# A change to a kernel

A Trainium2 kernel in Tile. Each change is traced through the code before it is run; then its result is given, and at the end why.

## The inputs

From the reference program:

~~~python
D_MODEL = 1024
BATCH = 1
SEQ = 1024
DEPTH = 2
DEC_BATCH = 1
DEC_SEQ = 32
PAST_LEN = 1024
CHUNK = 64
PLE_DIM = 256
N_MIXERS = 2
N_SSD = (DEPTH + 1) // 2
N_MLA = DEPTH // 2
EPS = 1e-6
SSD_D_INNER = 2 * D_MODEL
SSD_HEAD_DIM = 64
SSD_HEADS = SSD_D_INNER // SSD_HEAD_DIM
SSD_GROUPS = 8
SSD_HPG = SSD_HEADS // SSD_GROUPS
SSD_STATE = 128
SSD_CONV_W = 4
SSD_CONV_DIM = SSD_D_INNER + 2 * SSD_GROUPS * SSD_STATE
SSD_IN = SSD_D_INNER + SSD_CONV_DIM + SSD_HEADS
SSD_CHUNK = CHUNK
MLA_HEADS = 16
MLA_NOPE = 64
MLA_ROPE = 32
MLA_V = 64
MLA_Q_LORA = 384
MLA_KV_LORA = 256
MLA_QK = MLA_NOPE + MLA_ROPE
MLA_WIDTH = MLA_HEADS * MLA_V
MLA_IN = MLA_Q_LORA + MLA_KV_LORA + MLA_ROPE + MLA_WIDTH
ROPE_BASE = 10000.0
Q_BLOCK = 128
kernel_name = "hybrid_ssd_mla_streaming_step"
F32 = jnp.float32
~~~

The reference program's inputs, by name, type and shape:

~~~text
x_prompt: float32 [1, 1024, 1024]
x_sample: float32 [1, 32, 1024]
cache_conv: float32 [1, 1, 3, 4096]
state_ssm: float32 [1, 1, 32, 64, 128]
cache_kv_latent: float32 [1, 1, 1024, 256]
cache_k_rope: float32 [1, 1, 1024, 32]
p_prompt: float32 [2, 1, 1024, 256]
p_sample: float32 [2, 1, 32, 256]
ln_w: float32 [2, 1024]
ssd_in_w: float32 [1, 1024, 6176]
ssd_conv_w: float32 [1, 4, 4096]
ssd_conv_b: float32 [1, 4096]
ssd_dt_bias: float32 [1, 32]
ssd_A_log: float32 [1, 32]
ssd_D: float32 [1, 32]
ssd_norm_w: float32 [1, 2048]
ssd_out_w: float32 [1, 2048, 1024]
mla_in_w: float32 [1, 1024, 1696]
mla_q_a_norm: float32 [1, 384]
mla_q_b_w: float32 [1, 384, 1536]
mla_kv_a_norm: float32 [1, 256]
mla_kv_b_w: float32 [1, 256, 2048]
mla_q_nope_norm: float32 [1, 64]
mla_q_rope_norm: float32 [1, 32]
mla_k_nope_norm: float32 [1, 64]
mla_k_rope_norm: float32 [1, 32]
mla_out_w: float32 [1, 1024, 1024]
ple_up_w: float32 [2, 256, 1024]
ple_norm_w: float32 [2, 1024]
ple_gate_w: float32 [2, 1024, 1024]
~~~

## The kernel

This version passes the check below. Parts that the changes do not touch are left out, as marked.

~~~python
import itertools
import math
from contextlib import ExitStack
import numpy as np
import concourse.bass as bass
import concourse.tile as tile
from concourse import mybir
F32 = mybir.dt.float32
F32R = mybir.dt.float32r
AF = mybir.ActivationFunctionType
ALU = mybir.AluOpType
AX = mybir.AxisListType
EPS = 1e-6
# ... lines 14 to 20 stand in the diff
T = 1056
HB = [(0, 528), (528, 528)]
SCALE = 96.0 ** -0.5
def _pv_layout():
    off, table = 0, {}
    for name, n in (
        ("lnw0", 8), ("lnw1", 8), ("plen0", 8), ("plen1", 8), ("cw", 128), ("cb", 32),
        ("cache", 96), ("D", 16), ("snw", 16), ("qan", 3), ("kvan", 2), ("qn", 1), ("qr", 1),
        ("qrs", 1), ("kn", 1), ("krn", 1), ("krs", 1), ("dtb", 1), ("alog", 1),
    ):
        table[name] = (off, n)
        off += n
    return table, off
PV, NPV = _pv_layout()
def layout(inp):
# ... lines 36 to 38 left out
    x = np.zeros((T1, 1024), np.float32)
    x[:1024] = g["x_prompt"][0]
    x[SMP1:] = g["x_sample"][0]
    A["xT"] = f(x.T.reshape(8, P, T1).transpose(1, 0, 2))
    inw = g["ssd_in_w"][0].reshape(8, P, 6176)
    cols = []
    for gr in range(8):
        cols += [4096 + 128 * gr, 5120 + 128 * gr, 2048 + 256 * gr, 2048 + 256 * gr + 128, 256 * gr, 256 * gr + 128]
    A["inW"] = f(np.stack([inw[:, :, c : c + P].transpose(1, 0, 2) for c in cols]))
    A["dtW"] = f(inw[:, :, 6144:].transpose(1, 0, 2))
    pv = np.zeros((P, NPV), np.float32)
    def put(name, a):
        o, n = PV[name]
        a = np.asarray(a)
        pv[: a.shape[0], o : o + n] = a.reshape(a.shape[0], n)
# ... lines 54 to 58 left out
    put("cw", g["ssd_conv_w"][0].reshape(4, 32, P).transpose(2, 1, 0))
    put("cb", col(g["ssd_conv_b"][0]))
    put("cache", g["cache_conv"][0, 0].reshape(3, 32, P).transpose(2, 1, 0))
    put("D", col(np.repeat(g["ssd_D"][0], 64)))
    put("snw", col(g["ssd_norm_w"][0]))
# ... lines 64 to 102 left out
    ident = np.eye(P, dtype=np.float32)
    tri = np.triu(np.ones((P, P), np.float32))
# ... lines 105 to 127 left out
    A["cst"] = f(np.stack([ident, tri], 1))
# ... lines 129 to 139 left out
    def tile(self, *a, tag, **kw):
        return self.tags.get(tag, self.rest).tile(*a, tag=tag, **kw)
class Ctx:
    whb = None
    def store(self, dst, src):
        self.nc.sync.dma_start(dst, src)
def bc_last(ap, n):
    return ap.unsqueeze(len(ap.shape)).to_broadcast(list(ap.shape) + [n])
def bc_mid(ap, n):
    return ap.unsqueeze(1).to_broadcast([ap.shape[0], n, ap.shape[1]])
# ... lines 150 to 160 stand in the diff
    raw = wp.tile([P, nk, m], F32, tag="wraw", name="wraw")
    nc.sync.dma_start(raw, src)
    if scale is not None:
        nc.gpsimd.tensor_tensor(raw, raw, bc_last(scale, m), op=ALU.mult)
    wh = wp.tile([P, nk, m], F32R, tag="wh", name="wh", bufs=c.whb)
    wl = wp.tile([P, nk, m], F32R, tag="wl", name="wl", bufs=c.whb)
    if eng_h:
        eng_h.tensor_copy(wh, raw)
    else:
        nc.scalar.activation(wh, raw, AF.Copy)
    nc.gpsimd.tensor_tensor(wl, raw, wh.bitcast(F32), op=ALU.subtract)
    return wh, wl
def gemm(c, ps, w, acts, sl, m=P, first=True, last=True):
    wh, wl = w
    n = len(acts)
    for k, (ah, al) in enumerate(acts):
        a, b = ah[:, sl], al[:, sl]
        for i, (ww, aa) in enumerate(((wh, a), (wh, b), (wl, a))):
            c.nc.tensor.matmul(ps, ww[:, k, :m], aa, start=first and k == 0 and i == 0, stop=last and k == n - 1 and i == 2)
def split(c, h, l, x, eng_h=None, eng_l=None):
    nc = c.nc
    (eng_h or (lambda o, i: nc.scalar.activation(o, i, AF.Copy)))(h, x)
    (eng_l or nc.vector).tensor_tensor(l, x, h.bitcast(F32), op=ALU.subtract)
def pvc(c, name, i=0, n=1, rows=P):
    o, _ = PV[name]
    return c.pv[:rows, o + i : o + i + n]
def up_product(c, i, piece, raw, tiles, ps_tile, evac, nb=1):
# ... lines 188 to 190 left out
    for k in range(2):
        x = raw()[:, :n]
        nc.sync.dma_start(x, I[f"pT{i}"][:, k, o : o + n])
        h, l = tiles()[:, :n], tiles()[:, :n]
        split(c, h, l, x)
        acts.append((h, l))
# ... lines 197 to 199 left out
    for m in range(8):
# ... lines 201 to 205 left out
        for a in range(na):
            ps = ps_tile()
            gemm(c, ps[:, :w_], w, acts, slice(w_ * a, w_ * a + w_))
            nc.scalar.activation(u[:, w_ * a : w_ * a + w_], ps[:, :w_], AF.Copy)
        c.store(c.u_d[i][m][:, o : o + n], u[:, :n])
        yield
def ones_sum(c, ps, h, l):
    c.nc.tensor.matmul(ps, c.ones_r, h, start=True, stop=False)
    c.nc.tensor.matmul(ps, c.ones_r, l, start=False, stop=True)
def phase_ssd(c, ctx):
    nc, tc, I, O = c.nc, c.tc, c.I, c.O
    es = ExitStack()
# ... lines 218 to 227 stand in the diff
            hh.append(hnp.tile([P, TILES1[j][1]], F32R, tag=f"hh{j}", name=f"hh{j}_{k}", bufs=8))
            hl.append(hnp.tile([P, TILES1[j][1]], F32R, tag=f"hl{j}", name=f"hl{j}_{k}", bufs=8))
        hn.append((hh, hl))
# ... lines 231 to 237 stand in the diff
        for j, (o, n) in enumerate(TILES1):
            xt = xp.tile([P, 8, n], F32, tag=f"xt{j}", name=f"xt{j}", bufs=1)
            for q in range(4):
                nc.sync.dma_start(xt[:, 2 * q : 2 * q + 2, :], I["xT"][:, 2 * q : 2 * q + 2, o : o + n])
# ... lines 242 to 248 stand in the diff
                if j and q % 2:
                    nc.gpsimd.tensor_tensor(sq[1], xt[:, 2 * q + 1], xt[:, 2 * q + 1], op=ALU.mult)
                elif j == 0:
                    nc.vector.tensor_tensor(sq[1], xt[:, 2 * q + 1], xt[:, 2 * q + 1], op=ALU.mult)
                else:
                    nc.scalar.activation(sq[1], xt[:, 2 * q + 1], AF.Square)
                nc.vector.tensor_tensor(sq[0], sq[0], sq[1], op=ALU.add)
                nc.tensor.matmul(ps[:, :n], c.ones, sq[0], start=q == 0, stop=q == 3)
            r = xp.tile([P, n], F32, tag="r", name=f"r{j}")
            rsqrt(nc, c, r, ps[:, :n], 1.0 / 1024, c.eps)
            if j == 0:
                busy(r, 2)
            for k in range(8):
                hf = xp.tile([P, n], F32, tag="hf", name=f"hf{j}_{k}", bufs=3)
                nc.vector.scalar_tensor_tensor(hf, xt[:, k], pvc(c, "lnw0", k), r, op0=ALU.mult, op1=ALU.mult)
                hh, hl = hn[j][0][k], hn[j][1][k]
                nc.scalar.activation(hh, hf, AF.Copy)
                (nc.vector if k % 4 == 1 else nc.gpsimd).tensor_tensor(hl, hf, hh.bitcast(F32), op=ALU.subtract)
    def mblock(*blocks, ws=None):
        ws = ws or [load_weight(c, wsrc, 8, m) for wsrc, m, _ in blocks]
        for j, (o, n) in enumerate(TILES1):
            for w, (_, m, evac) in zip(ws, blocks):
                ps = mm.tile([P, 512], F32, tag="mm", name="mm")
                acts = list(zip(hn[j][0], hn[j][1]))
                gemm(c, ps[:m, :n], w, acts, slice(0, n), m)
                evac(j, o, n, ps[:m, :n])
    def raw_block(wsrc, *with_, ws=None):
        raw = kp.tile([P, 3 + T1], F32, tag="raw", name="raw", bufs=RAWB)
        def ev(j, o, n, ps):
            nc.scalar.activation(raw[:, 3 + o : 3 + o + n], ps, AF.Copy)
        mblock(*with_, (wsrc, P, ev), ws=ws)
        return raw
    tokT = kp.tile([P, 9, 96], F32, name="tokT")
    cd_all = kp.tile([P, 32, 9], F32, name="cd_all")
# ... lines 283 to 285 left out
    acs_d = c.dp.tile([32, T1], F32, name="acs_d")
    ea_d = c.dp.tile([32, T1], F32, name="ea_d")
    cd_d = c.dp.tile([32, 9], F32, name="cd_d")
    with tc.tile_pool(name="dt", bufs=1) as dp:
        def t(name):
            return dp.tile([32, T1], F32, name=name, tag=name)
        xr = t("xr")
        first = raw_block(I["inW"][0], (I["dtW"], 32, lambda j, o, n, ps: nc.scalar.activation(
            xr[:, o : o + n], ps, AF.Identity, bias=pvc(c, "dtb", rows=32))), ws=early)
        e, w, w2, pp = t("e"), t("w"), t("w2"), t("pp")
        nc.scalar.activation(e, xr, AF.Abs)
        nc.scalar.activation(e, e, AF.Exp, scale=-1.0)
        nc.vector.tensor_scalar(w, e, 2.0, None, op0=ALU.add)
# ... lines 299 to 302 left out
        for d in (15, 13, 11, 9, 7, 5, 3):
            nc.vector.scalar_tensor_tensor(pp, pp, 1.0 / d, w2, op0=ALU.add, op1=ALU.mult)
        nc.vector.scalar_tensor_tensor(pp, pp, 1.0, w, op0=ALU.add, op1=ALU.mult)
        nc.vector.tensor_scalar(xr, xr, 0.0, None, op0=ALU.max)
        stk = dp.tile([96, T1], F32, name="stk", tag="stk")
        dtv = stk[0:32]
        nc.vector.scalar_tensor_tensor(dtv, pp, 2.0, xr, op0=ALU.mult, op1=ALU.add)
        aneg = dp.tile([32, 1], F32, name="aneg", tag="aneg")
        nc.scalar.activation(aneg, pvc(c, "alog", rows=32), AF.Exp)
# ... lines 312 to 316 left out
        nc.gpsimd.memset(msk[:, SMP1 : SMP1 + 1], 0.0)
        acs = t("acs")
        nc.vector.tensor_tensor_scan(acs, msk, w, 0.0, op0=ALU.mult, op1=ALU.add)
        nc.gpsimd.dma_start(acs_d, acs)
        nc.scalar.activation(e, acs, AF.Exp)
        nc.gpsimd.dma_start(ea_d, e)
        cdt = dp.tile([32, 9], F32, name="cdt", tag="cdt")
        nc.vector.tensor_copy(cdt[:, 0:8], e[:, 127:1024:128])
        nc.vector.tensor_copy(cdt[:, 8:9], e[:, T1 - 1 : T1])
        nc.gpsimd.dma_start(cd_d, cdt)
        nc.gpsimd.dma_start(cd_all, cd_d.partition_broadcast(P))
        nc.vector.tensor_copy(stk[32:64], acs)
        w3 = w2
        nc.vector.tensor_tensor(
            w3[:, 0:1024].rearrange("p (a b) -> p a b", b=128),
            bc_last(acs[:, 127:1024:128], 128),
            acs[:, 0:1024].rearrange("p (a b) -> p a b", b=128), op=ALU.subtract)
        nc.vector.tensor_tensor(w3[:, SMP1:], acs[:, T1 - 1 : T1].to_broadcast([32, 32]), acs[:, SMP1:], op=ALU.subtract)
        nc.vector.memset(w3[:, 1024:SMP1], 0.0)
        nc.scalar.activation(w3, w3, AF.Exp)
# ... lines 337 to 343 stand in the diff
    def conv_block(wsrc, b, raw=None):
        raw = raw or raw_block(wsrc)
        nc.gpsimd.memset(raw[:, 0:3], 0.0)
        nc.gpsimd.tensor_copy(raw[:, SMP1 : SMP1 + 3], pvc(c, "cache", 3 * b, 3))
        nc.gpsimd.tensor_copy(conv_c[:, b, 0], raw[:, 1024:1027])
        nc.gpsimd.tensor_copy(conv_c[:, b, 1], raw[:, T1 : T1 + 3])
        xh = kp.tile([P, T1], F32, tag="cx", name="cx", bufs=6)
# ... lines 351 to 461 stand in the diff
        Ss[g]["C"] = conv_block(I["inW"][6 * g + 1], 24 + g)
    def x_block(g, b):
        Ss[g].setdefault("x", []).append(conv_block(I["inW"][6 * g + 2 + b], 2 * g + b))
    G = c.ngroups
    bc_blocks(0)
    x_block(0, 0)
    x_block(0, 1)
    for g in range(G):
        scan_group(g, Ss[g])
        if g + 1 < G:
            bc_blocks(g + 1)
        if g:
            gate(g - 1, 0, Ss[g - 1])
            gate(g - 1, 1, Ss[g - 1])
        if g + 1 < G:
            x_block(g + 1, 0)
# ... lines 478 to 485 stand in the diff
            up = up_product(c, 0, (0, T), lambda: kp.tile([P, T1], F32, tag="cx", name="upr", bufs=6),
                            lambda: kp.tile([P, 3 + T1], F32R, tag="raw", name="upx", bufs=RAWB),
                            lambda: mm.tile([P, 512], F32, tag="mm", name="mm"),
# ... lines 489 to 496 stand in the diff
def pair(ap, n=264):
    return ap.rearrange("p (a n) -> p a n", a=2)
def mm2(c, name):
    return c.ps.tile([P, 2, 512], F32, tag="mm2", name=name, bufs=3)
def gemm2(c, ps, w, acts, kofs=0, nk=None, m=P, first=True, last=True):
    for a in range(2):
        gemm(c, ps[:m, a, :264], w, acts, slice(264 * a, 264 * a + 264), m, first, last)
def sumsq(c, pool, x, acc, first):
    nc = c.nc
    if first:
        nc.scalar.activation(acc, x, AF.Square)
    else:
        sq = pool.tile([P, 528], F32, tag="sq", name="sq", bufs=2)
        nc.scalar.activation(sq, x, AF.Square)
        nc.gpsimd.tensor_tensor(acc, acc, sq, op=ALU.add)
def norm_r(c, pool, acc, n, tag):
    nc = c.nc
    ps = c.ps.tile([P, 2, 512], F32, tag="n2", name="n2", bufs=1)
# ... lines 515 to 517 left out
    rsqrt(nc, c, pair(r), ps[:, :, :264], 1.0 / n, c.eps)
    return r
def op_tile(pools, low):
    pool, bufs = pools[0 if low else 1]
    return pool.tile([P, 528], F32R, tag="yhl", name="yhl", bufs=bufs)
def phase_out(c, src_d, W, nkb, res, hpool, tmp, ypool, pool, first, early):
    nc = c.nc
    hs, rs = [], []
    for hf, (o, n) in enumerate(HB):
        acts = []
        for k in range(nkb):
            raw = pool.tile([P, 528], F32, tag="yraw", name="yraw", bufs=RAWY)
            nc.sync.dma_start(raw, src_d[k][:, o : o + n])
            yh, yl = (op_tile(ypool, (hf * nkb + k) % 16 < 8) for _ in range(2))
            split(c, yh, yl, raw)
            acts.append((yh, yl))
# ... lines 534 to 547 left out
        for m in range(8):
# ... lines 549 to 555 left out
            xr = pool.tile([P, 528], F32, tag="xres", name="xres", bufs=2)
            nc.sync.dma_start(xr, res[m][:, o : o + n])
            h = pool.tile([P, 528], F32, tag="hf", name="hf", bufs=2)
            nc.vector.tensor_tensor(pair(h), ps[:, :, :264], pair(xr), op=ALU.add)
            hh = hpool.tile([P, 528], F32R, tag="hH", name="hH", bufs=16)
            hl = hpool.tile([P, 528], F32R, tag="hL", name="hL", bufs=16)
            split(c, hh, hl, h)
            sumsq(c, tmp, h, acc, m == 0)
            row.append((hh, hl))
        hs.append(row)
        rs.append(lambda acc=acc: norm_r(c, tmp, acc, 1024, "r"))
    return hs, rs
def phase_ple(c, i, hs, rs, pool, emit):
# ... lines 569 to 571 left out
    for m in range(8):
        wg = load_weight(c, I[f"gateW{i}"][m], 8, P, scale=pvc(c, f"plen{i}", 0, 8))
        for hf, (o, n) in enumerate(HB):
            u = tile_("yraw", RAWY, "u")
            nc.sync.dma_start(u, c.u_d[i][m][:, o : o + n])
            hr = tile_("xres", 2, "hr")
            hh, hl = hs[hf][m]
            nc.gpsimd.tensor_tensor(hr, hh.bitcast(F32), hl.bitcast(F32), op=ALU.add)
            last = i and m == 7 and hf
            if last:
                pgs = [mm2(c, "pg")[:, 0, :264] for _ in range(2)]
                for a in range(2):
                    gemm(c, pgs[a], wg, hs[hf], slice(264 * a, 264 * a + 264))
            else:
                pg = mm2(c, "pg")
                gemm2(c, pg, wg, hs[hf])
            if m == 0:
                rs[hf] = rs[hf]()
            t1 = tile_("hf", 2, "t1")
            for a, w_ in ((0, 264), (264, 264)) if last else ((0, 528),):
                cols = slice(a, a + w_)
                tv, uv, rv = t1[:, cols], u[:, cols], rs[hf][:, cols]
                if w_ == 528:
# ... lines 595 to 603 stand in the diff
    def wt(name, tag):
        return yt.tile([P, 528], F32, tag=tag, name=name, bufs=RAWY if tag == "yraw" else 2)
    def mblock(wsrc, m, evac):
        w = load_weight(c, wsrc, 8, m, scale=pvc(c, "lnw1", 0, 8))
        for hf in range(2):
            ps = mm2(c, "psi")
            gemm2(c, ps, w, h1s[hf], m=m)
            if callable(r1[hf]):
                r1[hf] = r1[hf]()
            evac(hf, ps[:m, :, :264])
    def latent(nblk, wofs, n, wname, done):
        raws = [[None] * nblk for _ in range(2)]
        accs = [None, None]
        for b in range(nblk):
            def ev(hf, ps, b=b):
                raw = mt.tile([P, 528], F32, tag="w", name="lraw", bufs=7)
                nc.vector.tensor_tensor(pair(raw), ps, pair(r1[hf]), op=ALU.mult)
                if b == 0:
                    accs[hf] = tmp.tile([P, 528], F32, tag="acc", name="acc", bufs=2)
                sumsq(c, tmp, raw, accs[hf], b == 0)
                raws[hf][b] = raw
            mblock(I["miW"][wofs + b], P, ev)
        for hf in range(2):
            r = norm_r(c, tmp, accs[hf], n, "rl")
            for b in range(nblk):
                raw = raws[hf][b]
                nc.vector.scalar_tensor_tensor(raw, raw, pvc(c, wname, b), r, op0=ALU.mult, op1=ALU.mult)
                done(b, hf, raw)
    def split_to(pairs, cols, x, xs):
        h, l = pairs
        hv, lv = h[:, cols], l[:, cols]
        nc.scalar.activation(hv, x[:, xs], AF.Copy)
        nc.vector.tensor_tensor(lv, x[:, xs], hv.bitcast(F32), op=ALU.subtract)
    def kv_done(b, hf, x):
        o = 528 * hf
        c.store(O["lat_o"][b, :, o : o + 528], x)
        n = 528 if hf == 0 else 496
        split_to(st.latp[b], slice(o, o + n), x, slice(0, n))
        if hf == 1:
            split_to(st.lats[b], slice(1024, 1056), x, slice(496, 528))
            nc.gpsimd.tensor_copy(st.latn[:, b], x[:, 496:528])
    latent(2, 0, 256, "kvan", kv_done)
    def ev_kr(hf, ps):
        cs = slice(528 * hf, 528 * hf + 528)
        kraw, ksq, krr = wt("kraw", "hf")[:32], wt("ksq", "xres")[:32], wt("krr", "xres")[:32]
        cosk, sink, kswp = (wt(n, "yraw")[:32] for n in ("cosk", "sink", "kswp"))
        nc.sync.dma_start(cosk, I["cosT"][:32, cs])
        nc.sync.dma_start(sink, I["sinT"][:32, cs])
        nc.vector.tensor_tensor(pair(kraw), ps, pair(r1[hf][:32]), op=ALU.mult)
        nc.scalar.activation(ksq, kraw, AF.Square)
        pn = c.ps.tile([P, 2, 512], F32, tag="n2", name="n2", bufs=1)
        for a in range(2):
            nc.tensor.matmul(pn[:32, a, :264], c.bd32[:32, :32], ksq[:, 264 * a : 264 * a + 264], start=True, stop=True)
        rsqrt(nc, c, pair(krr), pn[:32, :, :264], 1.0 / 32, c.eps[:32])
        nc.sync.dma_start(kswp[0:16], kraw[16:32])
        nc.sync.dma_start(kswp[16:32], kraw[0:16])
        nc.vector.scalar_tensor_tensor(cosk, kraw, pvc(c, "krn", rows=32), cosk, op0=ALU.mult, op1=ALU.mult)
        nc.vector.scalar_tensor_tensor(sink, kswp, pvc(c, "krs", rows=32), sink, op0=ALU.mult, op1=ALU.mult)
        nc.vector.tensor_tensor(cosk, cosk, sink, op=ALU.add)
        nc.vector.tensor_tensor(cosk, cosk, krr, op=ALU.mult)
        c.store(O["kr_o"][:, cs], cosk)
        for q in range(4):
            c.store(c.kr_d[32 * q : 32 * q + 32, cs], cosk)
    mblock(I["krW"], 32, ev_kr)
    def qa_done(b, hf, x):
        split_to(st.qan[b], slice(528 * hf, 528 * hf + 528), x, slice(0, 528))
        if hf == 1:
            nc.gpsimd.tensor_copy(st.qanf[:, b], x[:, 496:528])
    latent(3, 2, 384, "qan", qa_done)
    latents_done()
# ... lines 674 to 683 stand in the diff
    n = x.shape[-1]
    sq = (pool or c.pre).tile([P, 352 if pool else 512], F32, tag="hsq", name="hsq", bufs=2)[:, :n]
    c.nc.scalar.activation(x, ps, AF.Copy)
    c.nc.scalar.activation(sq, ps, AF.Square)
    return sq
def head_norm(c, x, sq, w, bd):
    nc = c.nc
    n = x.shape[-1]
    pn = c.ps.tile([P, 512], F32, tag="mm", name="hn", bufs=2)
    nc.tensor.matmul(pn[:, :n], bd[0], sq, start=True, stop=True)
    r = c.pre.tile([P, 512], F32, tag="hr_", name="hr_", bufs=2)
    rsqrt(nc, c, r[:, :n], pn[:, :n], 1.0 / bd[1], c.eps)
    nc.vector.scalar_tensor_tensor(x, x, w, r[:, :n], op0=ALU.mult, op1=ALU.mult)
def parts(par):
    return slice(64 * par, 64 * par + 64)
def rope_rows(par, i=0):
    o = 32 * i + (64 if par == 0 else 0)
    return slice(o, o + 32)
# ... lines 702 to 704 left out
def phase_sample(c, st, ahead):
    nc, tc, I, O = c.nc, c.tc, c.I, c.O
    es, esk = ExitStack(), ExitStack()
    sp = es.enter_context(tc.tile_pool(name="smp", bufs=1, side="right", reuse_waits="tile"))
    sk = esk.enter_context(tc.tile_pool(name="smpk", bufs=1, side="right", reuse_waits="tile"))
    NA = 352
    def bank(name, tag="mm"):
        return c.ps.tile([P, 512], F32, tag=tag, name=name, bufs=2)
    units, kt = [], {}
    def key_gemm(p, a):
        if a == 0:
            kt[p] = (
                sk.tile([P, T], F32R, tag="kh", name=f"skh{p}", bufs=KEYB),
                sk.tile([P, T], F32R, tag="kl", name=f"skl{p}", bufs=KEYB),
                load_weight(c, I["kW"][p], 2, P, wp=None if p else st.kw),
            )
        ps = bank("psk", "s1")
        gemm(c, ps[:, :NA], kt[p][2], st.lats, slice(NA * a, NA * a + NA))
        x = sk.tile([P, NA], F32, tag="hx", name="hx", bufs=2)
        units.append((p, a, x, head_sq(c, ps[:, :NA], x, sk)))
    def key_norm():
        p, a, x, sq = units.pop(0)
        cols = slice(NA * a, NA * a + NA)
        head_norm(c, x, sq, pvc(c, "kn"), (c.bd64, 64))
        h, l = kt[p][0], kt[p][1]
        nc.scalar.activation(h[:, cols], x, AF.Copy)
        nc.vector.tensor_tensor(l[:, cols], x, h[:, cols].bitcast(F32), op=ALU.subtract)
    up = itertools.chain(*(
        up_product(c, 1, (o, NA), lambda: sp.tile([P, NA], F32, tag="upe", name="upr", bufs=2),
                   lambda: sp.tile([P, NA], F32R, tag="upx", name="upx", bufs=4), lambda: bank("pup", "st"),
# ... lines 735 to 748 left out
    nc.scalar.activation(krs, krn, AF.Copy)
    nc.vector.tensor_tensor(krs[64:96], krn[64:96], krs[64:96].bitcast(F32), op=ALU.subtract)
    qs = sp.tile([32, 16, 96], F32, tag="t1", name="qs")
    qsf = qs.rearrange("p h d -> p (h d)")
    for v in range(6):
        w = sk.tile([P, 3, 256], F32, tag="qw", name="qw", bufs=2)
        nc.sync.dma_start(w, I["qbN"][v])
        ps = bank("psq", "o")
        for k in range(3):
            nc.tensor.matmul(ps[:32, :256], st.qanf[:, k], w[:, k], start=k == 0, stop=k == 2)
        nc.scalar.activation(qsf[:, 256 * v : 256 * v + 256], ps[:32, :256], AF.Copy)
        unit()
# ... lines 761 to 766 stand in the diff
    nc.vector.tensor_reduce(rr[:, 0], sq[:, :, 0:64], axis=AX.X, op=ALU.add)
    nc.vector.tensor_reduce(rr[:, 1], sq[:, :, 64:96], axis=AX.X, op=ALU.add)
    rsqrt(nc, c, rr[:, 0], rr[:, 0], 1.0 / 64, c.eps[:32])
    rsqrt(nc, c, rr[:, 1], rr[:, 1], 1.0 / 32, c.eps[:32])
    wq = sp.tile([32, 96], F32, name="wq")
    nc.sync.dma_start(wq, I["wq32"])
    cs = sp.tile([32, 64], F32, name="cs")
    nc.sync.dma_start(cs, I["cs32"])
    nc.vector.tensor_tensor(qs[:, :, 64:96], qs[:, :, 64:96], bc_last(rr[:, 1], 32), op=ALU.mult)
    nc.vector.tensor_tensor(qs[:, :, 64:96], qs[:, :, 64:96], bc_mid(wq[:, 64:96], 16), op=ALU.mult)
    t = sk.tile([32, 16, 32], F32, tag="qw", name="qt", bufs=2)
    nc.vector.tensor_tensor(t[:, :, 0:16], qs[:, :, 80:96], bc_mid(cs[:, 32:48], 16), op=ALU.mult)
    nc.vector.tensor_tensor(t[:, :, 16:32], qs[:, :, 64:80], bc_mid(cs[:, 48:64], 16), op=ALU.mult)
    nc.vector.tensor_tensor(qs[:, :, 64:96], qs[:, :, 64:96], bc_mid(cs[:, 0:32], 16), op=ALU.mult)
    q3 = sp.tile([32, 16, 3, 32], F32, tag="t2", name="q3")
    for i in range(3):
        nc.vector.tensor_tensor(q3[:, :, i], qs[:, :, 64:96], t, op=ALU.add)
# ... lines 784 to 786 left out
    nc.vector.tensor_tensor(qn, qs[:, :, 0:64], bc_last(rr[:, 0], 64), op=ALU.mult)
    nc.vector.tensor_tensor(qn, qn, bc_mid(wq[:, 0:64], 16), op=ALU.mult)
# ... lines 789 to 792 left out
    for h in range(16):
        nc.tensor.transpose(pq[:96, 32 * h : 32 * h + 32], q3[:, h].rearrange("p a d -> p (a d)"), c.ident[:32, :32])
    nc.scalar.activation(qrt, pq[:96], AF.Copy)
    nc.vector.tensor_tensor(qrt[32:64], pq[32:64], qrt[32:64].bitcast(F32), op=ALU.subtract)
# ... lines 797 to 801 left out
    for p in range(8):
        nc.tensor.transpose(pq2[:, 32 * p : 32 * p + 32], qn[:, 2 * p : 2 * p + 2].rearrange("p a d -> p (a d)"), c.ident[:32, :32])
    pqv = pq2[:, :256].rearrange("p (a q) -> p a q", q=32)
    for par in range(2):
        r = parts(par)
        for b in range(2):
            col = slice(64 * b + 32 * par, 64 * b + 32 * par + 32)
# ... lines 809 to 815 left out
    def scores(g):
# ... lines 817 to 819 left out
        for a in range(3):
            cols = slice(NA * a, NA * a + NA)
# ... lines 822 to 836 left out
    def output(g, pp, mx):
        ppf = pp.rearrange("p a n -> p (a n)")
        pt = sp.tile([P, 9, 128], F32, tag="t1", name="pt")
# ... lines 840 to 843 left out
        for q0, nt in ((0, 4), (4, 4), (8, 1)):
            L = 128 if nt == 4 else 32
# ... lines 846 to 854 left out
        for t in range(9):
            L = 128 if t < 8 else 32
# ... lines 857 to 907 left out
class Prompt:
    def __init__(self, c, st):
        self.c, self.st, self.x = c, st, {}
        self.tag = "st"
    def rope_block(self, g):
# ... lines 913 to 916 left out
        for a in range(2):
            cols = slice(512 * a, 512 * a + 512)
# ... lines 919 to 926 left out
        for a in range(2):
            cols = slice(512 * a, 512 * a + 512)
# ... lines 929 to 961 left out
def phase_prompt(c, st, pr, before):
    nc, tc, I, O = c.nc, c.tc, c.I, c.O
    es = ExitStack()
    ap_ = es.enter_context(tc.tile_pool(name="att", bufs=1, reuse_waits="tile"))
    before()
    aq = es.enter_context(tc.tile_pool(name="att2", bufs=1, reuse_waits="tile"))
    krt = ap_.tile([P, 1024], F32, tag="op", name="krt")
    nc.sync.dma_start(krt, c.kr_d[:, :1024])
    bufs = []
# ... lines 971 to 982 left out
    def fill(p):
        i, x = p % 2, pr.x.pop(p)
        qk = bufs[i]
        for par in range(2):
# ... lines 987 to 993 left out
            for a in range(4):
                cols = slice(512 * (a % 2), 512 * (a % 2) + 512)
# ... lines 996 to 1001 left out
            ps = c.ps.tile([P, 512], F32, tag="mm", name="psv", bufs=2)
# ... lines 1003 to 1048 left out
            ps = c.ps.tile([P, 512], F32, tag="st", name="st", bufs=2)
# ... lines 1050 to 1086 left out
    def pair(p, vt, opair):
        for par in range(2):
            yield from head(vt, p % 2, par, opair)
# ... lines 1090 to 1096 left out
    for p in range(8):
# ... lines 1098 to 1101 left out
        streams = [(pair(p, vt, opair), 24, 0.0)]
        if p < 7:
            fill(p + 1)
            streams.append((itertools.chain(row_max(1 - i, 0), row_max(1 - i, 1)), 16, LEAD))
        if p < 6:
            streams.append((itertools.chain(pr.prep(p + 2), pr.rope_block(g + 1) if i == 0 else ()), 6 if i == 0 else 4, LEAD))
# ... lines 1108 to 1110 left out
        for a in range(2):
            cols = slice(512 * a, 512 * a + 512)
            nc.gpsimd.tensor_tensor(opair[:, cols], opair[:, cols], sg[:, cols], op=ALU.mult)
        c.store(c.o_d[p][:, :1024], opair)
    es.close()
def build(tc, nc, I, O, dbg=None, ngroups=8, upto=9):
# ... lines 1117 to 1120 left out
    with ctx:
        cp = ctx.enter_context(tc.tile_pool(name="const", bufs=1))
        wp_es = ExitStack()
        c.wp = wp_es.enter_context(tc.tile_pool(name="wts", bufs=2, side="right"))
        c.dp = ctx.enter_context(tc.tile_pool(name="dscr", bufs=1, space=bass.MemoryType.DRAM))
        def scratch(name, shape):
            return [c.dp.tile(shape[1:], F32, name=f"{name}{i}") for i in range(shape[0])]
        c.y_d = scratch("y_d", [16, P, T])
# ... lines 1129 to 1133 left out
        c.pv = cp.tile([P, NPV], F32, name="pv")
        cst = cp.tile([P, 2, P], F32, name="cst")
        c.ident, c.tri = cst[:, 0], cst[:, 1]
        c.ones = cp.tile([P, P], F32, name="ones")
        nc.vector.memset(c.ones, 1.0)
        c.ones_r = cp.tile([P, P], F32R, name="ones_r")
        nc.vector.tensor_copy(c.ones_r, c.ones)
        bd = cp.tile([P, 2, P], F32, name="bd")
        def load_constants():
# ... lines 1143 to 1148 stand in the diff
        nc.vector.memset(c.eps, EPS)
        nc.scalar.preload_act_table_set("natural_log_exp_and_others")
        phase_ssd(c, ctx)
        if upto < 2:
            return
        opened = []
        def stop():
            for e in reversed(opened):
                e.close()
        def pool(name, side="left", **kw):
            e = ExitStack()
            opened.append(e)
            return e.enter_context(tc.tile_pool(name=name, side=side, reuse_waits="tile", **{"bufs": 1, **kw})), e
        c.ps, ps_es = pool("psA", space=bass.MemoryType.PSUM)
# ... lines 1163 to 1165 left out
        yp = ((ypa, 16), (ypb, 17))
        tmp, tmp_es = pool("tmpA", "right")
        hp, hp_es = pool("hp")
        hs, rs = phase_out(c, c.y_d, I["outW"], 16, I["xres"], hp, tmp, yp, yt, 3, (8,))
        h1s = [[None] * 8 for _ in range(2)]
        accs = [None, None]
        def emit0(m, o, h1):
            hf = o // 528
            c.store(c.h1_d[m][:, o : o + 528], h1)
            hh, hl = (op_tile(yp, m < 4) for _ in range(2))
            split(c, hh, hl, h1)
            h1s[hf][m] = (hh, hl)
# ... lines 1178 to 1180 left out
        phase_ple(c, 0, hs, rs, yt, emit0)
# ... lines 1182 to 1185 left out
        st = Ctx()
        st.qan = [(mp.tile([P, T], F32R, name=f"qanH{k}"), mp.tile([P, T], F32R, name=f"qanL{k}")) for k in range(3)]
        st.latp = [(mp.tile([P, 1024], F32R, name=f"lpH{k}"), mp.tile([P, 1024], F32R, name=f"lpL{k}")) for k in range(2)]
        sp_, sp_es = pool("lats")
        st.lats = [(sp_.tile([P, T], F32R, name=f"lsH{k}"), sp_.tile([P, T], F32R, name=f"lsL{k}")) for k in range(2)]
        st.latn = sp_.tile([P, 2, 32], F32, name="latn")
        st.qanf = sp_.tile([P, 3, 32], F32, name="qanf")
        mt, mt_es = pool("mt")
        r1 = [lambda hf=hf: norm_r(c, tmp, accs[hf], 1024, "r") for hf in range(2)]
        for k in range(2):
            for a in range(2):
                raw = yt.tile([P, 528], F32, tag="yraw", name="lc", bufs=RAWY)[:, :512]
                nc.sync.dma_start(raw, I["latc"][:, k, 512 * a : 512 * a + 512])
                cols = slice(512 * a, 512 * a + 512)
                split(c, st.lats[k][0][:, cols], st.lats[k][1][:, cols], raw)
        kw_es = []
        def latents_done():
# ... lines 1203 to 1208 stand in the diff
        ypa_es.close()
        yt_es.close()
        wp_es.close()
        ps_es.close()
        c.wp, wp_es = pool("wtsB", "right", bufs=2)
        c.ps, ps_es = pool("psB", space=bass.MemoryType.PSUM)
        c.pre, pre_es = pool("pre", "right")
        pr = Prompt(c, st)
        rest = phase_sample(c, st, itertools.chain(pr.prep(0), pr.rope_block(0)))
        kw_es.pop().close()
        sp_es.close()
        phase_prompt(c, st, pr, rest)
# ... lines 1221 to 1226 left out
        c.ps, ps_es = pool("psD", space=bass.MemoryType.PSUM)
# ... lines 1228 to 1234 left out
        yp = ((opa, 16), (opb, 16))
        tmp, tmp_es = pool("tmpD")
        hp, hp_es = pool("hp2", "right")
        hs, rs = phase_out(c, c.o_d, I["oW"], 8, c.h1_d, hp, tmp, yp, yt, 2, (7,))
        phase_ple(c, 1, hs, rs, yt, lambda m, o, h1: c.store(
# ... lines 1240 to 1248 left out
def kernel(**inputs):
# ... lines 1250 to 1253 left out
    I = {k[3:]: nc.dram_tensor(k, v.shape, mybir.dt.from_np(v.dtype), kind="ExternalInput").ap() for k, v in arrays.items()}
# ... lines 1255 to 1269 left out
~~~

## The check

Each version is built for the chip and then run in the instruction-level simulator with its race detector on. The run must end, and the outputs must be finite and agree with the reference within bounds. A version can fail by a data race, a semaphore race, a deadlock, NaN or inf, wrong values, a read of memory that it has not written, or a refusal by the build. The simulator fills memory that was never written with NaN and refuses most reads of bytes that still belong to an earlier tile. Tile gives a tile its slot at its first write; tiles of one tag take their slots in the order in which the code first writes them, while other ready work may be reordered; a deadlock over slots is found when the kernel is built.

## Change 1, to the kernel above

~~~diff
--- before.py
+++ after.py
@@ -14,7 +14,7 @@
 BIG = 2.0 ** 100
 P = 128
 T1 = 1060
-RAWB = 7
+RAWB = 6
 RAWY = 5
 TILES1 = [(0, 384), (384, 384), (768, 292)]
 SMP1 = 1028
@@ -150,11 +150,9 @@
 def rsqrt(nc, c, out, ps, scale, eps):
     nc.scalar.activation(out, ps, AF.Ln, bias=eps, scale=scale)
     nc.scalar.activation(out, out, AF.Exp, scale=-0.5)
-def sigmoid(nc, out, x):
-    nc.scalar.activation(out, x, AF.Exp, scale=-1.0)
-    nc.vector.tensor_scalar(out, out, 1e30, None, op0=ALU.min)
-    nc.scalar.activation(out, out, AF.Ln, bias=1.0)
-    nc.scalar.activation(out, out, AF.Exp, scale=-1.0)
+def sigmoid2(nc, out, th, x, scale=0.5):
+    nc.scalar.activation(th, x, AF.Tanh, scale=scale)
+    nc.vector.scalar_tensor_tensor(out, th, 1.0, out, op0=ALU.add, op1=ALU.mult)
 def load_weight(c, src, nk, m, scale=None, eng_h=None, wp=None):
     nc = c.nc
     wp = wp or c.wp
@@ -218,10 +216,7 @@
     hnp = es.enter_context(tc.tile_pool(name="hn", bufs=1, side="right"))
     hn = []
     mm = es.enter_context(tc.tile_pool(name="ps_mm", bufs=3, space=bass.MemoryType.PSUM))
-    pt = es.enter_context(tc.tile_pool(name="ps_tr", bufs=2, space=bass.MemoryType.PSUM))
-    py = es.enter_context(tc.tile_pool(name="ps_y", bufs=1, space=bass.MemoryType.PSUM))
-    pst = es.enter_context(tc.tile_pool(name="ps_st", bufs=1, space=bass.MemoryType.PSUM))
-    pn = es.enter_context(tc.tile_pool(name="ps_n", bufs=1, space=bass.MemoryType.PSUM))
+    pc = es.enter_context(tc.tile_pool(name="ps_c", bufs=1, space=bass.MemoryType.PSUM))
     for j in range(3):
         hh, hl = [], []
         for k in range(8):
@@ -231,7 +226,7 @@
     kp = es.enter_context(tc.tile_pool(name="keep", bufs=1))
     with tc.tile_pool(name="xin", bufs=2, side="right") as xp:
         def busy(x, k):
-            ps = pt.tile([P, 512], F32, tag="tr", name="busy")
+            ps = pc.tile([P, 512], F32, tag="trx", name="busy")
             for _ in range(k):
                 nc.tensor.matmul(ps[:, : x.shape[-1]], c.ones, x, start=True, stop=True)
         busy(c.ones, 10)
@@ -242,7 +237,7 @@
             if j == 0:
                 c.load_constants()
                 early = [load_weight(c, I["dtW"], 8, 32, eng_h=nc.vector), load_weight(c, I["inW"][0], 8, P, eng_h=nc.vector)]
-            ps = pn.tile([P, 512], F32, tag="n", name=f"psn{j}")
+            ps = pc.tile([P, 512], F32, tag="st", name=f"psn{j}")
             for q in range(4):
                 sq = [xp.tile([P, n], F32, tag="sq", name=f"sq{j}_{q}", bufs=6) for _ in range(2)]
                 nc.scalar.activation(sq[0], xt[:, 2 * q], AF.Square)
@@ -337,7 +332,7 @@
         nc.vector.tensor_tensor(stk[64:96], w3, dtv, op=ALU.mult)
         for ch in range(9):
             o, L = (ch * 128, 128) if ch < 8 else (SMP1, 32)
-            ps = pn.tile([P, 512], F32, tag="n", name="pstk")
+            ps = mm.tile([P, 512], F32, tag="mm", name="pstk")
             nc.tensor.transpose(ps[:L, :96], stk[:, o : o + L], c.ident[:96, :96])
             nc.vector.tensor_copy(tokT[:L, ch], ps[:L, :96])
     wk = es.enter_context(tc.tile_pool(name="work", bufs=1))
@@ -351,111 +346,121 @@
         nc.scalar.activation(xh, raw[:, 0:T1], AF.Identity, scale=pvc(c, "cw", 4 * b), bias=pvc(c, "cb", b))
         for k in (1, 2, 3):
             nc.vector.scalar_tensor_tensor(xh, raw[:, k : k + T1], pvc(c, "cw", 4 * b + k), xh, op0=ALU.mult, op1=ALU.add)
-        th = raw[:, 0:T1]
-        sigmoid(nc, th, xh)
-        nc.vector.tensor_tensor(xh, th, xh, op=ALU.mult)
+        sigmoid2(nc, xh, raw[:, 0:T1], xh, 1.0)
         return xh
     def gate(g, b, S):
         z = raw_block(I["inW"][6 * g + 4 + b])[:, 3:]
         th = kp.tile([P, 3 + T1], F32, tag="raw", name="zs", bufs=RAWB)[:, 3:]
-        sigmoid(nc, th, z)
-        nc.gpsimd.tensor_tensor(z, th, z, op=ALU.mult)
-        for j, (o, n) in enumerate(TILES1):
-            yb = S["y"][j][:, b, :n]
-            nc.gpsimd.tensor_tensor(yb, yb, z[:, o : o + n], op=ALU.mult)
+        sigmoid2(nc, z, th, z)
+        yb = S["y"][:, b]
+        nc.gpsimd.tensor_tensor(yb, yb, z, op=ALU.mult)
     def scan_group(g, S):
+        y = S["y"] = wk.tile([P, 2, T1], F32, tag="y", name="y", bufs=2)
+        nc.gpsimd.memset(y[:, :, 1024:SMP1], 0.0)
         hT = None
-        ys = S["y"] = []
-        for j in range(3):
-            y = wk.tile([P, 2, 384], F32, tag="y", name=f"y{j}", bufs=6)
-            ys.append(y)
-        nc.gpsimd.memset(ys[2][:, :, 256:260], 0.0)
-        for ch in range(9):
-            o, L = (ch * 128, 128) if ch < 8 else (SMP1, 32)
-            j = min(ch // 3, 2)
-            oy = o - TILES1[j][0]
-            cs = slice(o, o + L)
-            if ch == 8:
+        hs = slice(4 * g, 4 * g + 4)
+        for q in range(5):
+            chs = (2 * q, 2 * q + 1) if q < 4 else (8,)
+            nc_, L = (2, 128) if q < 4 else (1, 32)
+            W = nc_ * L
+            o = 256 * q if q < 4 else SMP1
+            cs = slice(o, o + W)
+            if q == 4:
                 nc.scalar.dma_start(O["ssm_o"][0][:, 256 * g : 256 * g + 256], hT)
                 hT = wk.tile([P, 256], F32, tag="hT", name="hT0", bufs=3)
                 nc.sync.dma_start(hT, I["h0T"][:, 256 * g : 256 * g + 256])
-            ab = wk.tile([P, 4, 128], F32, tag="ab", name="ab", bufs=2)
-            nc.sync.dma_start(ab[:L, :, :L], acs_d[4 * g : 4 * g + 4, cs].partition_broadcast(L))
-            eb = wk.tile([P, 2, 128], F32, tag="eb", name="eb", bufs=2)
+            ex = wk.tile([P, 4, 256], F32, tag="ex", name="ex", bufs=2)[:L, :, :W]
+            nc.sync.dma_start(ex, acs_d[hs, cs].partition_broadcast(L))
+            eb = wk.tile([P, 2, 256], F32, tag="eb", name="eb", bufs=2)[:, :, :W]
             for hf in range(2):
-                nc.sync.dma_start(eb[64 * hf : 64 * hf + 64, :, :L], ea_d[4 * g + hf : 4 * g + 4 : 2, cs].partition_broadcast(64))
-            tr = pt.tile([P, 512], F32, tag="tr", name="tr")
-            nc.tensor.transpose(tr[:L, 0:128], S["x"][0][:, cs], c.ident)
-            nc.tensor.transpose(tr[:L, 128:256], S["x"][1][:, cs], c.ident)
-            nc.tensor.transpose(tr[:L, 256:384], S["B"][:, cs], c.ident)
-            nc.tensor.matmul(tr[:L, 384 : 384 + L], S["B"][:, cs], S["C"][:, cs], start=True, stop=True)
-            xv = tr[:L, 0:256].rearrange("p (h q) -> p h q", q=64)
-            xd = wk.tile([P, 256], F32, tag="xd", name="xd", bufs=2)
-            xe = wk.tile([P, 256], F32, tag="xe", name="xe", bufs=2)
-            bt = wk.tile([P, 128], F32, tag="bt", name="bt", bufs=2)
-            cbm = wk.tile([P, 128], F32, tag="cbm", name="cbm", bufs=2)
-            hs = slice(4 * g, 4 * g + 4)
-            nc.vector.tensor_tensor(xd[:L].rearrange("p (h q) -> p h q", q=64), xv, bc_last(tokT[:L, ch, 4 * g : 4 * g + 4], 64), op=ALU.mult)
-            nc.vector.tensor_tensor(xe[:L].rearrange("p (h q) -> p h q", q=64), xv, bc_last(tokT[:L, ch, 64 + 4 * g : 64 + 4 * g + 4], 64), op=ALU.mult)
-            nc.scalar.activation(bt[:L], tr[:L, 256:384], AF.Copy)
-            nc.vector.tensor_tensor(cbm[:L, :L], tr[:L, 384 : 384 + L], c.tri[:L, :L], op=ALU.mult)
-            dm = wk.tile([P, 4, 128], F32, tag="dm", name="dm", bufs=2)
-            for h in range(4):
-                nc.vector.tensor_scalar(dm[:L, h, :L], ab[:L, h, :L], tokT[:L, ch, 32 + 4 * g + h : 33 + 4 * g + h], 0.0, op0=ALU.subtract, op1=ALU.min)
-            ex = wk.tile([P, 4, 128], F32, tag="ex", name="ex", bufs=2)
-            nc.scalar.activation(ex[:L, :, :L], dm[:L, :, :L], AF.Exp)
-            nc.vector.tensor_tensor(ex[:L, :, :L], ex[:L, :, :L], bc_mid(cbm[:L, :L], 4), op=ALU.mult)
-            yp = py.tile([P, 2, 2, 128], F32, tag="y", name="yp")
-            if hT is not None:
+                nc.sync.dma_start(eb[64 * hf : 64 * hf + 64], ea_d[4 * g + hf : 4 * g + 4 : 2, cs].partition_broadcast(64))
+            trx = pc.tile([P, 2, 256], F32, tag="trx", name="trx")
+            trb = pc.tile([P, 2, 256], F32, tag="trb", name="trb")
+            for i in range(nc_):
+                cc = slice(o + L * i, o + L * i + L)
+                nc.tensor.transpose(trx[:L, i, 0:128], S["x"][0][:, cc], c.ident)
+                nc.tensor.transpose(trx[:L, i, 128:256], S["x"][1][:, cc], c.ident)
+                nc.tensor.transpose(trb[:L, i, 0:128], S["B"][:, cc], c.ident)
+            for i in range(nc_):
+                cc = slice(o + L * i, o + L * i + L)
+                nc.tensor.matmul(trb[:L, i, 128 : 128 + L], S["B"][:, cc], S["C"][:, cc], start=True, stop=True)
+            def tok(a):
+                return tokT[:L, chs[0] : chs[0] + nc_, a + 4 * g : a + 4 * g + 4]
+            xv = trx[:L, :nc_].rearrange("p c (h q) -> p c h q", q=64)
+            xd, xe = (wk.tile([P, 2, 256], F32, tag=t, name=t, bufs=2)[:L, :nc_] for t in ("xd", "xe"))
+            nc.vector.tensor_tensor(xe.rearrange("p c (h q) -> p c h q", q=64), xv, bc_last(tok(64), 64), op=ALU.mult)
+            bt = wk.tile([P, 2, 128], F32, tag="bt", name="bt", bufs=2)[:L, :nc_]
+            nc.scalar.activation(bt, trb[:L, :nc_, 0:128], AF.Copy)
+            st = pc.tile([P, 2, 256], F32, tag="st", name="st")
+            for i in range(nc_):
+                nc.tensor.matmul(st[:, i], bt[:, i], xe[:, i], start=True, stop=True)
+            nc.vector.tensor_tensor(xd.rearrange("p c (h q) -> p c h q", q=64), xv, bc_last(tok(0), 64), op=ALU.mult)
+            cbm = wk.tile([P, 256], F32, tag="cbm", name="cbm", bufs=2)[:L, :W]
+            nc.vector.tensor_tensor(cbm.rearrange("p (c l) -> p c l", c=nc_), trb[:L, :nc_, 128 : 128 + L],
+                                    bc_mid(c.tri[:L, :L], nc_), op=ALU.mult)
+            dv = ex.rearrange("p h (c l) -> p h c l", c=nc_)
+            nc.vector.tensor_tensor(dv, dv, bc_last(tok(32).rearrange("p c h -> p h c"), L), op=ALU.subtract)
+            nc.scalar.activation(ex, ex, AF.Exp)
+            nc.vector.scalar_tensor_tensor(ex, ex, 1.0, bc_mid(cbm, 4), op0=ALU.min, op1=ALU.mult)
+            yd = pc.tile([P, 2, 256], F32, tag="yd", name="yd")
+            yf = pc.tile([P, 2, 256], F32, tag="yf", name="yf")
+            hts = []
+            for i, ch in enumerate(chs):
+                hts.append(hT)
+                hN = wk.tile([P, 256], F32, tag="hT", name="hT", bufs=3)
+                if hT is None:
+                    nc.vector.tensor_copy(hN, st[:, i])
+                else:
+                    hm = wk.tile([P, 256], F32, tag="hm", name="hm")
+                    nc.gpsimd.tensor_tensor(hm.rearrange("p (h q) -> p h q", q=64), hT.rearrange("p (h q) -> p h q", q=64),
+                                            bc_last(cd_all[:, hs, ch], 64), op=ALU.mult)
+                    nc.vector.tensor_tensor(hN, hm, st[:, i], op=ALU.add)
+                hT = hN
+            def off(i):
+                if hts[i] is not None:
+                    for b in range(2):
+                        nc.tensor.matmul(yf[:, b, L * i : L * i + L], hts[i][:, 128 * b : 128 * b + 128],
+                                         S["C"][:, o + L * i : o + L * i + L], start=True, stop=True)
+            off(0)
+            for i in range(nc_):
+                for h in range(4):
+                    b, hf = h // 2, h % 2
+                    nc.tensor.matmul(yd[64 * hf : 64 * hf + 64, b, L * i : L * i + L], xd[:, i, 64 * h : 64 * h + 64],
+                                     ex[:, h, L * i : L * i + L], start=True, stop=True)
+            if nc_ == 2:
+                off(1)
+            f = 0 if hts[0] is not None else L
+            t1 = wk.tile([P, 2, 256], F32, tag="t1", name="t1")
+            nc.vector.tensor_tensor(t1[:, :, f:W], yf[:, :, f:W], eb[:, :, f:W], op=ALU.mult)
+            if f:
+                nc.vector.tensor_copy(y[:, :, o : o + f], yd[:, :, :f])
+            nc.vector.tensor_tensor(y[:, :, o + f : o + W], yd[:, :, f:W], t1[:, :, f:W], op=ALU.add)
+            if q >= 3:
+                d = slice(0, 1024) if q == 3 else cs
                 for b in range(2):
-                    nc.tensor.matmul(yp[:, b, 1, :L], hT[:, 128 * b : 128 * b + 128], S["C"][:, cs], start=True, stop=True)
-            for h in range(4):
-                b, hf = h // 2, h % 2
-                nc.tensor.matmul(yp[64 * hf : 64 * hf + 64, b, 0, :L], xd[:L, 64 * h : 64 * h + 64], ex[:L, h, :L], start=True, stop=True)
-            st = pst.tile([P, 512], F32, tag="st", name="st")
-            nc.tensor.matmul(st[:, :256], bt[:L], xe[:L], start=True, stop=True)
-            hN = wk.tile([P, 256], F32, tag="hT", name="hT", bufs=3)
-            if hT is None:
-                nc.vector.tensor_copy(hN, st[:, :256])
-            else:
-                hm = wk.tile([P, 256], F32, tag="hm", name="hm")
-                nc.gpsimd.tensor_tensor(hm.rearrange("p (h q) -> p h q", q=64), hT.rearrange("p (h q) -> p h q", q=64),
-                                        bc_last(cd_all[:, hs, ch], 64), op=ALU.mult)
-                nc.vector.tensor_tensor(hN, hm, st[:, :256], op=ALU.add)
-            yo = ys[j][:, :, oy : oy + L]
-            if hT is None:
-                nc.vector.tensor_copy(yo, yp[:, :, 0, :L])
-            else:
-                t1 = wk.tile([P, 2, 128], F32, tag="t1", name="t1")
-                nc.vector.tensor_tensor(t1[:, :, :L], yp[:, :, 1, :L], eb[:, :, :L], op=ALU.mult)
-                nc.vector.tensor_tensor(yo, yp[:, :, 0, :L], t1[:, :, :L], op=ALU.add)
-            hT = hN
-            if ch in (2, 5, 8):
-                o, n = TILES1[j]
-                for b in range(2):
-                    yb = ys[j][:, b, :n]
-                    nc.vector.scalar_tensor_tensor(yb, S["x"][b][:, o : o + n], pvc(c, "D", 2 * g + b), yb, op0=ALU.mult, op1=ALU.add)
+                    nc.vector.scalar_tensor_tensor(y[:, b, d], S["x"][b][:, d], pvc(c, "D", 2 * g + b), y[:, b, d],
+                                                   op0=ALU.mult, op1=ALU.add)
         nc.scalar.dma_start(O["ssm_o"][1][:, 256 * g : 256 * g + 256], hT)
-    def finish(g, S, j):
-        o, n = TILES1[j]
-        y = S["y"][j]
-        sq = wk.tile([P, 2, 384], F32, tag="sq", name="ysq")
-        nc.scalar.activation(sq[:, :, :n], y[:, :, :n], AF.Square)
-        ss = sq[:, 0, :n]
-        nc.gpsimd.tensor_tensor(ss, ss, sq[:, 1, :n], op=ALU.add)
-        sh, sl = (wk.tile([P, 384], F32R, tag=f"ys{x}", name=f"ys{x}")[:, :n] for x in "hl")
-        split(c, sh, sl, ss, eng_l=nc.gpsimd)
-        ps = pn.tile([P, 512], F32, tag="n", name="psy")
-        ones_sum(c, ps[:, :n], sh, sl)
-        r = wk.tile([P, 384], F32, tag="yr", name="yr")
-        rsqrt(nc, c, r[:, :n], ps[:, :n], 1.0 / 256, c.eps)
+    def finish(g, S):
+        y = S["y"]
+        r = wk.tile([P, T1], F32, tag="yr", name="yr")
+        for o, n in TILES1:
+            yj = y[:, :, o : o + n]
+            sq = wk.tile([P, 2, 384], F32, tag="sq", name="ysq")
+            nc.scalar.activation(sq[:, :, :n], yj, AF.Square)
+            ss = sq[:, 0, :n]
+            nc.gpsimd.tensor_tensor(ss, ss, sq[:, 1, :n], op=ALU.add)
+            sh, sl = (wk.tile([P, 384], F32R, tag=f"ys{x}", name=f"ys{x}")[:, :n] for x in "hl")
+            split(c, sh, sl, ss, eng_l=nc.gpsimd)
+            ps = mm.tile([P, 512], F32, tag="mm", name="psy")
+            ones_sum(c, ps[:, :n], sh, sl)
+            nc.scalar.activation(r[:, o : o + n], ps[:, :n], AF.Copy)
+        rsqrt(nc, c, r, r, 1.0 / 1024, c.eps)
         for b in range(2):
-            yb = y[:, b, :n]
-            nc.vector.scalar_tensor_tensor(yb, yb, pvc(c, "snw", 2 * g + b), r[:, :n], op0=ALU.mult, op1=ALU.mult)
-            np_ = min(n, 1024 - o)
-            c.store(c.y_d[2 * g + b][:, o : o + np_], yb[:, :np_])
-            if j == 2:
-                c.store(c.y_d[2 * g + b][:, 1024:], yb[:, 260:292])
+            yb = y[:, b]
+            nc.vector.scalar_tensor_tensor(yb, yb, pvc(c, "snw", 2 * g + b), r, op0=ALU.mult, op1=ALU.mult)
+            c.store(c.y_d[2 * g + b][:, :1024], yb[:, :1024])
+            c.store(c.y_d[2 * g + b][:, 1024:], yb[:, SMP1:])
     Ss = [{} for _ in range(9)]
     def bc_blocks(g):
         Ss[g]["B"] = conv_block(I["inW"][6 * g], 16 + g, None if g else first)
@@ -478,8 +483,7 @@
         else:
             gate(g, 0, Ss[g])
         if g:
-            for j in range(3):
-                finish(g - 1, Ss[g - 1], j)
+            finish(g - 1, Ss[g - 1])
         if g + 1 < G:
             x_block(g + 1, 1)
         else:
@@ -489,8 +493,7 @@
                             lambda: kp.tile([P, T1], F32, tag="cx", name="upe", bufs=6), 4)
             next(up)
             gate(g, 1, Ss[g])
-            for j in range(3):
-                finish(g, Ss[g], j)
+            finish(g, Ss[g])
     run(up)
     nc.sync.dma_start(O["conv_o"], conv_c.rearrange("p b s k -> p b (s k)"))
     es.close()
@@ -595,9 +598,8 @@
                     nc.vector.tensor_tensor(pair(tv), pg[:, :, :264], pair(rv), op=ALU.mult)
                 else:
                     nc.vector.tensor_tensor(tv, pgs[a // 264], rv, op=ALU.mult)
-                sigmoid(nc, tv, tv)
-                nc.vector.tensor_tensor(uv, tv, uv, op=ALU.mult)
-                nc.vector.tensor_tensor(uv, uv, hr[:, cols], op=ALU.add)
+                sigmoid2(nc, uv, tv, tv)
+                nc.vector.scalar_tensor_tensor(uv, uv, 0.5, hr[:, cols], op0=ALU.mult, op1=ALU.add)
                 emit(m, o + a, uv)
 def phase_mla_in(c, h1s, r1, tmp, yt, mt, st, latents_done):
     nc, tc, I, O = c.nc, c.tc, c.I, c.O
@@ -674,10 +676,8 @@
     for b in range(8):
         def ev(hf, ps, b=b):
             gh = wt("gh", "hf")
-            nc.vector.tensor_tensor(pair(gh), ps, pair(r1[hf]), op=ALU.mult)
-            th = wt("gt", "xres")
-            sigmoid(nc, th, gh)
-            nc.vector.tensor_tensor(gh, th, gh, op=ALU.mult)
+            nc.vector.scalar_tensor_tensor(pair(gh), ps, 0.5, pair(r1[hf]), op0=ALU.mult, op1=ALU.mult)
+            sigmoid2(nc, gh, wt("gt", "xres"), gh, 1.0)
             c.store(c.sg_d[b][:, 528 * hf : 528 * hf + 528], gh)
         mblock(I["miW"][5 + b], P, ev)
 def head_sq(c, ps, x, pool=None):
@@ -761,6 +761,7 @@
         next(ahead, None)
         next(up, None)
     nc.sync.dma_start(latt[:, 0:8], I["latt"])
+    nc.scalar.preload_act_table_set("natural_log_exp_and_others")
     sq = sp.tile([32, 16, 96], F32, tag="t2", name="sqq")
     nc.scalar.activation(sq, qs, AF.Square)
     rr = sp.tile([32, 2, 16], F32, name="rr")
@@ -1143,6 +1144,10 @@
             nc.sync.dma_start(c.pv, I["pv"])
             nc.sync.dma_start(cst, I["cst"])
             nc.sync.dma_start(bd, I["bd"])
+            o, n = PV["cw"]
+            nc.vector.tensor_scalar(c.pv[:, o : o + n + 32], c.pv[:, o : o + n + 32], 0.5, None, op0=ALU.mult)
+            o, n = PV["snw"]
+            nc.vector.tensor_scalar(c.pv[:, o : o + n], c.pv[:, o : o + n], 0.5, None, op0=ALU.mult)
         c.load_constants = load_constants
         c.bd64, c.bd32 = bd[:, 0], bd[:, 1]
         c.eps = cp.tile([P, 1], F32, name="eps")
@@ -1203,6 +1208,7 @@
             mt_es.close()
             st.kw, e = pool("kw")
             kw_es.append(e)
+        nc.scalar.preload_act_table_set("natural_log_exp_and_others")
         phase_mla_in(c, h1s, r1, tmp, yt, mt, st, latents_done)
         tmp_es.close()
         ypb_es.close()
~~~

### Trace

1. Hunks in order.
- `RAWB` 7→6: slots of tag "raw".
- `sigmoid` gives way to `sigmoid2` (Tanh, then one DVE op).
- PSUM pools ps_tr, ps_y, ps_st, ps_n become `pc` with tags trx, trb, st, yd, yf.
- `busy` moves to "trx", `psn` to "st", `pstk` to "mm".
- `conv_block`, `gate`, `scan_group` (two chunks per trip, five trips) and `finish` (whole row) are rewritten, with `y` one [P,2,T1] tile, bufs=2.
- `phase_ple` and the MLA gate move to `sigmoid2`.
- Two more `preload_act_table_set` calls.
- `load_constants` halves pv columns cw+cb and snw.

2. PSUM banks. `mm` has 3 slots and `pc` five tags at bufs=1. Each tile is [P,512] or [P,2,256] F32, 2048 bytes, one bank: 3 + 5 = 8, exactly the eight banks. The old total was 3+2+1+1+1 = 8. It fits.

3. Halved constants. Offsets: lnw0, lnw1, plen0, plen1 take 0..31, cw 32..159, cb 160..191, cache from 192. `c.pv[:, o : o + n + 32]` is 32..191: cw and cb only. The cache stays raw. The DVE op follows the pv DMA in program order on the same tile, so Tile adds the wait. Readers come later.

4. Conv arithmetic. With halved weights and bias, xh = x/2. `sigmoid2(nc, xh, raw[:, 0:T1], xh, 1.0)` gives th = tanh(x/2) and (th+1)·x/2 = x·sigmoid(x). The raw view is overwritten only after the three taps and the `conv_c` copies; Tile orders these by tile history. Correct.

5. Gate and norm. z becomes (tanh(z/2)+1)·z = 2·silu(z), so y is doubled and its squares are four times larger. `rsqrt(nc, c, r, r, 1.0 / 1024, c.eps)` is 1/(4·256), so eps keeps its weight. The remaining factor 2 meets snw·0.5. Equal to the old result.

6. PLE and MLA. `sigmoid2(nc, uv, tv, tv)` leaves 2·sigmoid·u, and the next line multiplies by 0.5 and adds hr. The MLA gate stores 0.5·ps·r, then (tanh+1) times it: g·sigmoid(g). ps is the only PSUM input. Both hold.

7. Does every column of `y` get written? Trips q=0..3 cover o = 0, 256, 512, 768 with W=256; q=4 covers 1028..1059; the memset covers 1024..1027. At q=0, `hts[0]` is None, so f=128: columns 0..127 are copied from yd, and 128..255 take yd + t1. yf is written only by `off(1)`, columns 128..255, and only `f:W` is read. At q=1..4 f=0 and every yf column read is written, including q=4 with W=32. The D term runs over 0..1023 at q=3 and 1028..1059 at q=4. r is filled for 384+384+292 = 1060 columns before `rsqrt`. No unwritten read.

8. Shapes. xv is [L,nc,4,64]; `bc_last(tok(64), 64)` has steps 96, 1, 0: three free dims. dv is [L,4,nc,L] with steps 256, L, 1, against the permuted tok(32) with steps 1, 96, 0. The Trainium skill's page on DVE scalar operands gives `s3s3d3_tt` three 3-D patterns, and an operand's partition is separate from its element steps, so three free dims fit. tok(0), tok(32), tok(64) are dt, acs and w3·dt, as in stk. At q=4 `tokT[:32, 8]` is what ch=8 wrote. Each DVE op here has at most one PSUM input (xv, trb, yf, yd or st), and all GpSimd operands are SBUF.

9. PSUM written-bits. Several matmuls share a bank: st[:,0] and st[:,1]; eight in yd; four in yf; transposes and CB in trb. Each has start=True, stop=True. The Trainium skill's PSUM page says `first_mm` clears bits, not data, and nothing here accumulates across instructions. Earlier results survive. ScalarE and VectorE both read trb, but within one tile Tile serialises two engines on one bank.

10. State chain. For q≥1, `hts` = [h(2q-1), h(2q)], new tiles h(2q), h(2q+1). Tag "hT" has 3 slots: h(2q-1) stays live until `off(0)`; h(2q) takes the slot of h(2q-3), freed by the previous trip's `off(0)` and hm; h(2q+1) takes that of h(2q-2), freed by the previous `off(1)` and hm. All those are earlier in the code. At q=4, hT0 takes h5's slot and the last hN takes h6's. No wait points forward. The same holds for the single-slot st, yd, yf: their readers precede the next trip's writes.

11. Slots of "y" and "raw". y(g) needs y(g-2) free; `finish(g - 2)` ran in trip g-1. Good. The tightest raw point is the end: `next(up)` holds 4 upx tiles until `run(up)`, and `gate(g, 1)` needs z and th: 4+2 = 6 = RAWB. The tiles of `gate(g, 0)` are freed by their own multiply. Tag "cx" is six as before: four for g, two for g+1, and scan_group(g) ends its reads of x, B and C before x_block(g+1,0). It closes with no spare raw slot.

12. SBUF in phase_ssd, bytes per partition.
- const: pv 333·4=1332, cst 1024, ones and ones_r 1024, bd 1024, eps 4: 4408.
- wts at two slots each: 3·2·4096 = 24576.
- hn: 16·1060·4 = 67840.
- keep: tokT 3456, cd_all 1152, raw 6·4252=25512, cx 6·4240=25440, and 768 if conv_c is [P,32,2,3]: 56328.
- work: y 16960, hT 3072, ex 8192, eb 4096, xd+xe 8192, bt 2048, cbm 2048, hm 1024, t1 2048, sq 3072, ys 3072, yr 4240: 58064.

The sum is 211216; rounding each tile to 32 bytes adds about 440. The limit, about 208 KiB, is about 212,800. Roughly 1,200 bytes remain. `c.whb` and conv_c are set in unseen lines; a third wh/wl pair would add 8192 and would already have overrun the old total of about 209100. It fits on what is printed.

13. The dropped clamp. Old code took `min` 0 before Exp; now Exp runs on acs[t]−acs[s] unclamped. For t<s this is positive and could pass 88, giving inf in ex. The next DVE op is `op0=ALU.min` with 1.0, so inf becomes 1, then times cbm, which tri makes 0: no inf·0 is formed. For t≥s the exponent is ≤0. Whether a transient inf arises depends on A and dt, which are not printed. The old `sigmoid` also clamped after its Exp. Outputs stay finite.

14. Activation tables. Tanh may lie outside `natural_log_exp_and_others`; the ScalarE page says a back-end pass puts a load before each activation that needs one. The preloads are then a matter of time, not values.

15. Weighing. No fault is established. Riskiest is the unclamped Exp, closed by `op0=ALU.min, op1=ALU.mult`; next is the SBUF margin, closed by the sum in step 12. The forecast is a pass.

Verdict before the run: it passes the check (chance of passing: 80 in 100).

### Result

The version produced NaN or inf.

~~~text
NonfiniteError: dt.float32@ex_3336_set:[[1024, 128], [1, 1024]]_acted has 45 nonfinite elements, 0.034332275390625%
~~~

## Trying a fix

The message names `ex`, `[P, 4, 256]`, after an activation: 45 of 128·1024 = 131072 elements, 0.0343%, are nonfinite, so a full two-chunk trip. The subtract forms acs[t]−acs[s] for every pair. For t<s it is positive, because acs falls along a chunk, and beyond about 88 `nc.scalar.activation(ex, ex, AF.Exp)` returns inf. The change dropped the old `op1=ALU.min` with 0.0 ahead of Exp. Step 13 saw this overflow but judged it harmless, since `op0=ALU.min` with 1.0 follows; the check refuses the Exp result itself, before that line. The exponent therefore needs its ceiling between subtract and Exp. A ceiling of 0 is exact for t≥s and touches only pairs that `c.tri` zeroes. The other rewritten activations use Tanh, which is bounded, so the slip stands only here.

~~~diff
--- before.py
+++ after.py
@@ -401,4 +401,5 @@
             dv = ex.rearrange("p h (c l) -> p h c l", c=nc_)
             nc.vector.tensor_tensor(dv, dv, bc_last(tok(32).rearrange("p c h -> p h c"), L), op=ALU.subtract)
+            nc.vector.tensor_scalar(ex, ex, 0.0, None, op0=ALU.min)
             nc.scalar.activation(ex, ex, AF.Exp)
             nc.vector.scalar_tensor_tensor(ex, ex, 1.0, bc_mid(cbm, 4), op0=ALU.min, op1=ALU.mult)
~~~

Every exponent is now at most 0, so Exp gives at most about 1 and no inf; masked pairs still become 0 through `cbm`. The new op is in place on SBUF with two free dims, takes no slot and no byte, and Tile orders it by the tile's history. What remains is a second fault behind the first, such as wrong values in the later gates, which the trace found sound. A pass is likely. Chance of passing: 86 in 100.

The patched version passed the check.

The run confirms that the ceiling before Exp ends the refusal; the patched version was not run on a chip. The patch removes the overflow at the Exp and adds one DVE op per trip; the kept `ALU.min` with 1.0 is now redundant, up to the rounding of Exp. By the code's arithmetic the outputs are the same without the patch, so it only quiets the check. That acs falls along a chunk rests on left-out lines. "The other rewritten activations use Tanh" is false: `finish`, for one, has `nc.scalar.activation(sq[:, :, :n], yj, AF.Square)`.

## Why change 1 failed

The deciding rule is in the check, which lists "NaN or inf" among the failures without limiting it to outputs, so values on the way are judged too. The old `op1=ALU.min` with 0.0 kept every input of this Exp at or below 0. By the code's arithmetic only the checker objects: inf becomes 1 under the min, and `c.tri`, zero for t < s, makes the product 0. No chip run shows this.

The trace in hindsight. Step 13 went wrong. It found the exact line, noted that the exponent "could pass 88, giving inf in ex", and then closed on "Outputs stay finite". It assumed that only outputs are judged, although the check lists "NaN or inf" as a failure of its own, besides requiring finite outputs. Step 15 repeated this by closing the risk with `op0=ALU.min, op1=ALU.mult`.

The removed line showed the danger: it ended `0.0, op0=ALU.subtract, op1=ALU.min)` and stood before the Exp. The new code had its only clamp after the Exp, and `ex` holds all 128 × 128 pairs of a chunk, including those that `c.tri` discards. Step 13 should have counted a possible intermediate inf as the leading fault. The sum in step 12 recounts to 211216 bytes.

To carry over. When a change moves a clamp from before an Exp to after it, check the largest input over all elements, masked ones included, and whether the check rejects nonfinite intermediates as well as outputs.
